# A change to a kernel

A Trainium2 kernel in Tile for eight cores. Each change is traced through the code before it is run; then its result is given, and at the end why.

## The inputs

From the reference program:

~~~python
D_MODEL = 1024
BATCH = 1
SEQ = 256
DEPTH = 1
N_META = 16
CONV_W = D_MODEL // 2
CONV_GROUPS = 8
LRU_W = D_MODEL // 2
LRU_HEADS = 8
D_MIX = CONV_W + LRU_W
D_IN = 2 * CONV_W + 2 * LRU_W
CONV_K = 31
LRU_CONV_K = 4
RG_C = 8.0
N_EXPERTS = 32
TOP_K = 4
D_EXPERT = D_MODEL
SWIGLU_ALPHA = 1.702
SWIGLU_LIMIT = 7.0
NORM_EPS = 1e-6
LN_EPS = 1e-5
kernel_name = "hymba_conformer_rglru_moe_block"
_drawn_inputs = setup_float32
def setup_float32(seed: int = 0) -> dict:
    key = jax.random.key(0)
    ks = jax.random.split(key, 24)
    f32 = jnp.float32
    L = DEPTH
    nrm = lambda k, shape, fan_in: jax.random.normal(k, shape, f32) * (fan_in ** -0.5)
    small = lambda k, shape, s=0.02: jax.random.normal(k, shape, f32) * s
    blk = LRU_W // LRU_HEADS
    u = jax.random.uniform(ks[14], (L, LRU_W), f32, 0.9, 0.999)
    a0 = u ** (1.0 / RG_C)
    lam = jnp.log(a0) - jnp.log1p(-a0)
    return {
        "x": jax.random.normal(ks[0], (BATCH, SEQ, D_MODEL), f32),
        "meta_tokens": jax.random.normal(ks[1], (N_META, D_MODEL), f32),
        "g_mix": 1.0 + small(ks[2], (L, D_MODEL)),
        "w_in": nrm(ks[3], (L, D_MODEL, D_IN), D_MODEL),
        "conv_dw_w": nrm(ks[4], (L, CONV_K, CONV_W), CONV_K),
        "conv_dw_b": small(ks[5], (L, CONV_W)),
        "conv_ln_g": 1.0 + small(ks[6], (L, CONV_W)),
        "conv_ln_b": small(ks[7], (L, CONV_W)),
        "lru_conv_w": nrm(ks[8], (L, LRU_CONV_K, LRU_W), LRU_CONV_K),
        "lru_conv_b": small(ks[9], (L, LRU_W)),
        "lru_wa": nrm(ks[10], (L, LRU_HEADS, blk, blk), blk),
        "lru_ba": small(ks[11], (L, LRU_W)),
        "lru_wx": nrm(ks[12], (L, LRU_HEADS, blk, blk), blk),
        "lru_bx": small(ks[13], (L, LRU_W)),
        "lru_lambda": lam,
        "w_out": nrm(ks[15], (L, D_MIX, D_MODEL), D_MIX),
        "g_ffn": 1.0 + small(ks[16], (L, D_MODEL)),
        "w_router": nrm(ks[17], (L, D_MODEL, N_EXPERTS), D_MODEL),
        "b_router": small(ks[18], (L, N_EXPERTS), 0.01),
        "w_gate_up": nrm(ks[19], (L, N_EXPERTS, D_MODEL, 2 * D_EXPERT), D_MODEL),
        "b_gate_up": small(ks[20], (L, N_EXPERTS, 2 * D_EXPERT)),
        "w_down": nrm(ks[21], (L, N_EXPERTS, D_EXPERT, D_MODEL), D_EXPERT),
        "b_down": small(ks[22], (L, N_EXPERTS, D_MODEL)),
        "g_final": 1.0 + small(ks[23], (D_MODEL,)),
    }
def setup_float32(seed=0):
    import zlib
    import numpy as np
    out = dict(_drawn_inputs(seed))
    spreads = {}
    factors = {'lru_ba': 14.985, 'lru_bx': 10.75, 'b_gate_up': 5.563, 'b_down': 6.398, 'g_final': 8.45}
    for name, (base, spread) in spreads.items():
        noise = np.random.default_rng([zlib.crc32(name.encode()), seed]).standard_normal(out[name].shape)
        drawn = base * np.exp(spread * noise) if base else spread * noise
        out[name] = __import__('jax').numpy.asarray(drawn.astype(out[name].dtype))
    for name, factor in factors.items():
        out[name] = (out[name] * factor).astype(out[name].dtype)
    return out
def setup_inputs():
    return {k: jnp.asarray(v).astype(jnp.bfloat16) for k, v in setup_float32(0).items()}
~~~

## The kernel

This version passes the check below.

~~~python
import concourse.bass as bass
import concourse.tile as tile
from concourse import mybir
A = ("core_a", "core_b", "hbm")
F32 = mybir.dt.float32
BF = mybir.dt.bfloat16
OP = mybir.AluOpType
AF = mybir.ActivationFunctionType
GROUPS = [list(range(8))]
T = 272
NM = 16
C = 64
EXTRA = 256 - C
def input_shard_spec():
    return {
        "conv_dw_w": (None, None, A),
        "conv_dw_b": (None, A),
        "conv_ln_g": (None, A),
        "conv_ln_b": (None, A),
        "lru_conv_w": (None, None, A),
        "lru_conv_b": (None, A),
        "lru_wa": (None, A, None, None),
        "lru_ba": (None, A),
        "lru_wx": (None, A, None, None),
        "lru_bx": (None, A),
        "lru_lambda": (None, A),
        "w_out": (None, None, A),
        "w_router": (None, A, None),
        "w_gate_up": (None, A, None, None),
        "b_gate_up": (None, A, None),
        "w_down": (None, A, None, None),
        "b_down": (None, A, None),
    }
class K:
    pass
def kernel(tc, ins, outs):
    nc = tc.nc
    with (
        tc.sbuf_pool(name="const", bufs=1) as cp,
        tc.sbuf_pool(name="w", bufs=30) as wp,
        tc.psum_pool(name="ps", bufs=8) as pp,
    ):
        body(tc, nc, ins, outs, cp, wp, pp)
def body(tc, nc, ins, outs, cp, wp, pp):
    V, S, G, PE, SP = nc.vector, nc.scalar, nc.gpsimd, nc.tensor, nc.sync
    def sb(name, shape, dt, tag=None):
        return cp.tile(shape, dt, name=name, tag=tag or name)
    def ps(name, shape, dt=F32):
        return pp.tile(shape, dt, name=name, tag="ps")
    pid = SP.partition_id()
    pid_v = V.partition_id()
    warm = sb("warm", [128, 512], BF)
    V.memset(warm[:, 0:128], 1.0)
    V.memset(warm[:, 128:512], 1.0)
    onesf = sb("onesf", [128, 128], F32)
    V.memset(onesf[:], 1.0)
    ones = warm[:, 0:128]
    ident = sb("ident", [128, 128], BF)
    G.affine_select(out=ident[:], in_=ones, pattern=[[-1, 128]], compare_op=OP.is_equal,
                    fill=0.0, base=0, channel_multiplier=1)
    identf = sb("identf", [128, 128], F32)
    G.affine_select(out=identf[:], in_=onesf[:], pattern=[[-1, 128]], compare_op=OP.is_equal,
                    fill=0.0, base=0, channel_multiplier=1)
    ssq = sb("ssq", [128, 3], F32)
    V.memset(ssq[:], 1.0)
    nh = sb("nh", [128, 7], F32)
    V.memset(nh[:, 0:6], -0.5)
    V.memset(nh[:, 6:7], 0.5)
    eps = sb("eps", [128, 1], F32)
    V.memset(eps[:], 1e-6)
    sm = sb("sm", [128, 18], F32)
    V.memset(sm[:, 16:17], 0.0)
    S.activation(sm[:, 17:18], sm[:, 16:17], AF.Tanh)
    def warmup(n):
        wps = ps("wps", [128, 512])
        for _ in range(n):
            PE.matmul(wps[:], lhsT=ones, rhs=warm[:], start=True, stop=True)
    pcb = sb("pcb", [128, 4], BF)
    for n, lo, c in (("lru_lambda", 64, 0), ("lru_conv_b", 64, 1), ("conv_ln_g", 0, 2), ("conv_ln_b", 0, 3), ("lru_ba", 64, 2), ("lru_bx", 64, 3)):
        G.dma_start(out=pcb[lo:lo + 64, c:c + 1], in_=ins[n][0:1, :].rearrange("a c -> c a"))
    lamb = pcb[64:128, 0:1]
    warmup(9)
    xm = sb("xm", [NM, 1024], BF)
    xt = sb("xt", [128, 2, 1024], BF, "t4a")
    x0 = ins["x"][0]
    for i in range(2):
        SP.dma_start(out=xt[:, i, :], in_=x0[i * 128:(i + 1) * 128, :])
    gro = sb("gro", [16, 128], BF)
    SP.dma_start(out=xm[:], in_=ins["meta_tokens"][:, :])
    SP.dma_start(out=gro[0:8, :], in_=ins["g_mix"][0].rearrange("(k p) -> k p", p=128))
    win = sb("win", [128, 8, 2, 128], BF, "t4b")
    w_in = ins["w_in"][0]
    for half, lo, base in ((0, 0, 0), (1, 0, 512), (0, 64, 1024), (1, 64, 1536)):
        SP.dma_start(
            out=win[:, :, half, lo:lo + 64],
            in_=w_in[:, bass.ds(pid * 64 + base, 64)].rearrange("(k p) c -> p k c", p=128),
        )
    wgu = ins["w_gate_up"][0]
    wdn = ins["w_down"][0]
    wt = {}
    wlast = {}
    flight = []
    def stream(key, src, shape=(128, 2048), view=None):
        t = wp.tile([128, 2048], BF, name="w", tag="w")
        dst = t[:] if view is None else view(t)
        bi = SP.dma_start(out=dst, in_=src)
        if len(flight) >= 3:
            tc.add_manual_dep(bi.ins, flight[-3].ins.name,
                              mybir.DependencyInfo(mybir.DependencyClass.Sync, mybir.DependencyReason.DATA),
                              reason="bounded weight queue")
        flight.append(bi)
        wt[key] = t
    def gu(e, k):
        stream(("g", e, k), wgu[e, k * 128:(k + 1) * 128, :])
    vr = sb("vr", [35, 128], BF)
    for n, r, c in (("conv_dw_w", 0, 31), ("lru_conv_w", 31, 4)):
        SP.dma_start(out=vr[r:r + c, :].rearrange("r (u c) -> r u c", u=2), in_=ins[n][0].unsqueeze(1).to_broadcast([c, 2, 64]))
    cdb = sb("cdb", [1, 64], BF)
    SP.dma_start(out=cdb[:], in_=ins["conv_dw_b"][0:1, :])
    for k in range(3):
        gu(0, k)
    wax = sb("wax", [128, 2, 64], BF)
    for q, n in enumerate(("lru_wa", "lru_wx")):
        SP.dma_start(out=wax[64:128, q, :], in_=ins[n][0, 0])
    wo = sb("wo", [128, 8, 128], BF)
    for hh in range(2):
        SP.dma_start(
            out=wo[hh * 64:hh * 64 + 64, :, :],
            in_=ins["w_out"][0, hh * 512:(hh + 1) * 512, :].rearrange("(r p) c -> p r c", p=64),
        )
    for k in range(3, 6):
        gu(0, k)
    for e in range(4):
        for k in range(8):
            if (e, k) >= (0, 6):
                gu(e, k)
    for b in range(4):
        for e in range(4):
            src = wdn[e, :, b * 256:(b + 1) * 256].rearrange("(f p) n -> p f n", p=128)
            if (b, e) == (3, 3):
                for f0, f1 in ((0, 4), (4, 7), (7, 8)):
                    stream(("d", e, b, f0), src[:, f0:f1, :],
                           view=lambda t: t[:, 0:(f1 - f0) * 256].rearrange("p (f n) -> p f n", f=f1 - f0))
                    for f in range(f0, f1):
                        wlast[f] = wt["d", e, b, f0][:, (f - f0) * 256:(f - f0 + 1) * 256]
            else:
                stream(("d", e, b), src, view=lambda t: t[:].rearrange("p (f n) -> p f n", f=8))
    gmp = ps("gmp", [128, 8])
    PE.matmul(gmp[:], lhsT=gro[0:8, :], rhs=ident[0:8, 0:8], start=True, stop=True)
    gmf = sb("gmf", [128, 8], F32)
    S.activation(gmf[:], gmp[:], AF.Copy)
    H = slice(64, 128)
    lam = lamb
    S.activation(sm[H, 0:1], lam, AF.Abs)
    S.activation(sm[H, 1:2], sm[H, 0:1], AF.Exp, scale=-1.0)
    G.tensor_scalar(out=sm[H, 2:3], in0=sm[H, 1:2], scalar1=1.0, scalar2=None, op0=OP.add)
    S.activation(sm[H, 3:4], sm[H, 2:3], AF.Ln)
    G.tensor_scalar(out=sm[H, 4:5], in0=sm[H, 2:3], scalar1=1.0, scalar2=None, op0=OP.subtract)
    G.tensor_scalar(out=sm[H, 5:6], in0=sm[H, 4:5], scalar1=1e-30, scalar2=None, op0=OP.max)
    V.reciprocal(sm[H, 5:6], sm[H, 5:6])
    G.tensor_tensor(out=sm[H, 5:6], in0=sm[H, 5:6], in1=sm[H, 1:2], op=OP.mult)
    G.tensor_tensor(out=sm[H, 5:6], in0=sm[H, 5:6], in1=sm[H, 3:4], op=OP.mult)
    G.tensor_scalar(out=sm[H, 6:7], in0=sm[H, 4:5], scalar1=0.0, scalar2=None, op0=OP.is_equal)
    G.tensor_tensor(out=sm[H, 6:7], in0=sm[H, 6:7], in1=sm[H, 1:2], op=OP.mult)
    G.tensor_tensor(out=sm[H, 5:6], in0=sm[H, 5:6], in1=sm[H, 6:7], op=OP.add)
    G.tensor_scalar(out=sm[H, 7:8], in0=lam, scalar1=-1.0, scalar2=0.0, op0=OP.mult, op1=OP.max)
    G.tensor_tensor(out=sm[H, 5:6], in0=sm[H, 5:6], in1=sm[H, 7:8], op=OP.add)
    G.tensor_scalar(out=sm[H, 8:9], in0=sm[H, 5:6], scalar1=-4.0, scalar2=None, op0=OP.mult)
    G.tensor_scalar(out=sm[H, 9:10], in0=sm[H, 5:6], scalar1=4.0, scalar2=None, op0=OP.mult)
    junk = sb("junk", [128, 1024], BF)
    xmj = sb("xmj", [128, 1024], BF, "dg")
    V.scalar_tensor_tensor(out=xmj[:], in0=xt[:, 0, :], scalar=1.0, in1=xt[:, 0, :], op0=OP.mult, op1=OP.mult, accum_out=ssq[:, 0:1])
    S.activation(junk[:], xt[:, 1, :], AF.Square, accum_out=ssq[:, 1:2])
    V.scalar_tensor_tensor(out=xmj[0:NM, :], in0=xm[:], scalar=1.0, in1=xm[:], op0=OP.mult, op1=OP.mult, accum_out=ssq[0:NM, 2:3])
    rst = sb("rst", [128, 3], F32)
    V.tensor_scalar(out=rst[:], in0=ssq[:], scalar1=1.0 / 1024, scalar2=1e-6, op0=OP.mult, op1=OP.add)
    G.tensor_tensor(out=rst[:], in0=rst[:], in1=nh[:, 0:3], op=OP.pow)
    Lo = slice(0, 64)
    identh = sb("identh", [128, 64], F32)
    V.tensor_scalar(out=identh[0:64, :], in0=identf[0:64, 0:64], scalar1=0.5, scalar2=None, op0=OP.mult)
    V.tensor_scalar(out=identh[64:128, :], in0=identf[64:128, 64:128], scalar1=0.5, scalar2=None, op0=OP.mult)
    xhl = sb("xhl", [128, 2, 8, T], BF, "t8")
    xh, xl = xhl[:, 0, :, :], xhl[:, 1, :, :]
    pz = [ps("pz0", [128, T]), ps("pz1", [128, T])]
    def zstep(k):
        for q, xx in enumerate((xh, xl)):
            for h in (1, 0):
                PE.matmul(pz[h][:], lhsT=win[:, k, h, :], rhs=xx[:, k, :], start=(k == 0 and q == 0), stop=(k == 7 and q == 1))
    for k in range(8):
        tp = ps("tp", [128, T], BF)
        PE.transpose(tp[:, 0:NM], xm[:, k * 128:(k + 1) * 128], ident[0:NM, 0:NM])
        for i in range(2):
            PE.transpose(tp[:, NM + i * 128:NM + (i + 1) * 128], xt[:, i, k * 128:(k + 1) * 128], ident[:])
        S.activation(xh[:, k, :], tp[:], AF.Copy, scale=gmf[:, k:k + 1])
        V.scalar_tensor_tensor(out=xl[:, k, :], in0=tp[:], scalar=gmf[:, k:k + 1], in1=xh[:, k, :],
                               op0=OP.mult, op1=OP.subtract)
        if k == 3:
            pvp = ps("pvp", [128, 35])
            PE.matmul(pvp[:], lhsT=vr[:], rhs=ident[0:35, 0:35], start=True, stop=True)
            pv = sb("pv", [128, 35], F32)
            S.activation(pv[:], pvp[:], AF.Copy)
            dg = sb("dg", [128, 31, 64], BF)
            for eng, j0, j1 in ((G, 0, 14), (V, 14, 23), (V, 23, 31)):
                eng.tensor_tensor(
                    out=dg[:, j0:j1, :],
                    in0=identh[:].unsqueeze(1).to_broadcast([128, j1 - j0, 64]),
                    in1=pv[:, j0:j1].unsqueeze(2).to_broadcast([128, j1 - j0, 64]),
                    op=OP.mult,
                )
            G.tensor_scalar(out=sm[H, 10:12], in0=pcb[H, 2:4], scalar1=0.5, scalar2=None, op0=OP.mult)
            G.tensor_scalar(out=sm[Lo, 12:14], in0=pcb[Lo, 2:4], scalar1=0.5, scalar2=None, op0=OP.mult)
            G.tensor_copy(sm[H, 16:17], pcb[H, 1:2])
        if k >= 3:
            zstep(k - 3)
    G.dma_start(out=gro[8:16, :], in_=ins["g_ffn"][0].rearrange("(k p) -> k p", p=128))
    wr = sb("wr", [128, 32], BF)
    G.dma_start(out=wr[:], in_=ins["w_router"][0])
    brt = sb("brt", [1, 32], BF)
    G.dma_start(out=brt[:], in_=ins["b_router"][0:1, :])
    bgu = sb("bgu", [8, 4, 256], BF)
    G.dma_start(out=bgu[:], in_=ins["b_gate_up"][0].rearrange("e (t n) -> t e n", t=8))
    bd = sb("bd", [4, 1024], BF)
    G.dma_start(out=bd[:], in_=ins["b_down"][0])
    gfin = sb("gfin", [128, 256], BF)
    gv = ins["g_final"][:].rearrange("(b n) -> b n", b=4)
    for b in range(4):
        G.dma_start(out=gfin[b * 32:(b + 1) * 32, :], in_=gv[b:b + 1, :].to_broadcast([32, 256]))
    trif = sb("trif", [128, 128], F32, "tf")
    G.affine_select(out=trif[:], in_=onesf[:], pattern=[[1, 128]], compare_op=OP.is_gt,
                    fill=0.0, base=0, channel_multiplier=-1)
    tri = sb("tri", [128, 128], BF)
    G.tensor_copy(tri[:], trif[:])
    blk = sb("blk", [128, 128], F32)
    id32 = sb("id32", [128, 32], F32)
    G.tensor_copy(id32[0:32, :], identf[0:32, 0:32])
    for u in range(1, 4):
        G.tensor_copy(id32[u * 32:u * 32 + 32, :], identf[u * 32:u * 32 + 32, u * 32:u * 32 + 32])
    G.tensor_copy(blk[:].rearrange("p (u v) -> p u v", u=4), id32[:].unsqueeze(1).to_broadcast([128, 4, 32]))
    d8f = sb("d8f", [8, 8, C], F32, "tf")
    G.memset(d8f[:], 1.0)
    G.affine_select(out=d8f[:], in_=d8f[:], pattern=[[-1, 8], [0, C]], compare_op=OP.is_equal,
                    fill=0.0, base=0, channel_multiplier=1)
    d8 = sb("d8", [8, 8 * C], BF)
    G.tensor_copy(d8[:], d8f[:].rearrange("p a b -> p (a b)"))
    iot = sb("iot", [128, C], BF)
    G.iota(iot[:], pattern=[[1, C]], base=0, channel_multiplier=0, allow_small_or_imprecise_dtypes=True)
    zw = sb("zw", [128, 256], BF)
    G.memset(zw[:], 0.0)
    zf = sb("zf", [128, 16], F32)
    V.tensor_reduce(out=zf[:], in_=identf[:].rearrange("p (u v) -> p v u", v=16), axis=mybir.AxisListType.X, op=OP.add)
    V.tensor_copy(zw[:, 128:144], zf[:])
    e0 = sb("e0", [128, 8], F32)
    G.memset(e0[:], 0.0)
    G.memset(e0[:, 0:1], 1.0)
    rbp = ps("rbp", [128, T])
    dr = sb("dr", [128, 3, 128], F32)
    for i in range(3):
        n = 128 if i < 2 else NM
        V.tensor_scalar(out=dr[0:n, i, 0:n], in0=identf[0:n, 0:n], scalar1=rst[0:n, i:i + 1], scalar2=None, op0=OP.mult)
        dst = rbp[:, NM + i * 128:NM + (i + 1) * 128] if i < 2 else rbp[:, 0:NM]
        PE.matmul(dst, lhsT=onesf[0:n, :], rhs=dr[0:n, i, 0:n], start=True, stop=True)
    rb = sb("rb", [128, T], F32)
    V.tensor_copy(rb[:], rbp[:])
    for k in range(5, 8):
        zstep(k)
    za = sb("za", [128, 3 + T], F32)
    V.memset(za[:, 0:3], 0.0)
    zb = sb("zb", [128, T], F32)
    V.tensor_tensor(out=zb[:], in0=pz[1][:], in1=rb[:], op=OP.mult)
    V.tensor_tensor(out=za[:, 3:], in0=pz[0][:], in1=rb[:], op=OP.mult)
    th = sb("th", [64, T], F32)
    S.activation(th[:], zb[Lo, :], AF.Tanh, scale=0.5)
    uc = sb("uc", [64, T], F32)
    V.scalar_tensor_tensor(out=uc[:], in0=th[:], scalar=1.0, in1=za[Lo, 3:], op0=OP.add, op1=OP.mult)
    uhl = sb("uhl", [128, 14 + T], BF)
    V.memset(uhl[:, 0:14], 0.0)
    V.tensor_copy(uhl[Lo, 14:], uc[:])
    V.tensor_tensor(out=uhl[H, 14:], in0=uc[:], in1=uhl[Lo, 14:], op=OP.subtract)
    cv = [ps("cv0", [128, 64]), ps("cv1", [128, 64])]
    for i in range(2):
        PE.matmul(cv[i][:], lhsT=ones[0:1, :], rhs=cdb[:], start=True, stop=False)
        for j in range(31):
            PE.matmul(cv[i][:], lhsT=uhl[:, 128 * i + j:128 * i + j + 128], rhs=dg[:, j, :], start=False, stop=(j == 30))
    st = sb("st", [128, 2, 6], F32)
    for i in range(2):
        V.bn_stats(st[:, i, :], cv[i][:])
    sta = sb("sta", [128, 8, 12], F32)
    with tc.collective(replica_groups=GROUPS, shared_outs=[sta[:]], sems=1) as cc:
        inc = cc.remote_dma_broadcast_einops(sta[:], st[:].rearrange("p a b -> p (a b)"), remote_sem=cc.sems[0], repeat="R p f -> S p R f")
        cc.wait_inc(cc.sems[0], inc, acquire=[sta[:]])
    g1 = sb("g1", [128, T], F32)
    S.activation(g1[H, :], zb[H, :], AF.Square)
    V.tensor_scalar(out=g1[H, :], in0=g1[H, :], scalar1=0.044715, scalar2=1.0, op0=OP.mult, op1=OP.add)
    V.tensor_tensor(out=g1[H, :], in0=g1[H, :], in1=zb[H, :], op=OP.mult)
    S.activation(g1[H, :], g1[H, :], AF.Tanh, scale=0.7978845608028654)
    V.scalar_tensor_tensor(out=g1[H, :], in0=g1[H, :], scalar=1.0, in1=zb[H, :], op0=OP.add, op1=OP.mult)
    lf = sb("lf", [128, T], F32)
    V.tensor_scalar(out=lf[H, :], in0=za[H, 0:T], scalar1=pv[H, 31:32], scalar2=sm[H, 16:17], op0=OP.mult, op1=OP.add)
    for j in range(1, 4):
        V.scalar_tensor_tensor(out=lf[H, :], in0=za[H, j:j + T], scalar=pv[H, 31 + j:32 + j], in1=lf[H, :], op0=OP.mult, op1=OP.add)
    lhl = sb("lhl", [128, 2, T], BF)
    V.tensor_copy(lhl[H, 0, :], lf[H, :])
    V.tensor_tensor(out=lhl[H, 1, :], in0=lf[H, :], in1=lhl[H, 0, :], op=OP.subtract)
    pg = [ps("pg0", [128, T]), ps("pg1", [128, T])]
    for q in range(2):
        for v in range(2):
            PE.matmul(pg[q][H, :], lhsT=wax[H, q, :], rhs=lhl[H, v, :], start=(v == 0), stop=(v == 1))
    tr_ = sb("tr_", [128, T], F32, "th")
    ti_ = sb("ti_", [128, T], F32, "uc")
    S.activation(tr_[H, :], pg[0][H, :], AF.Tanh, scale=0.5, bias=sm[H, 10:11])
    S.activation(ti_[H, :], pg[1][H, :], AF.Tanh, scale=0.5, bias=sm[H, 11:12])
    aa = sb("aa", [128, T], F32, "rb")
    S.activation(aa[H, :], tr_[H, :], AF.Exp, scale=sm[H, 8:9], bias=sm[H, 8:9])
    tl = sb("tl", [128, T], F32)
    S.activation(tl[H, :], tr_[H, :], AF.Tanh, scale=sm[H, 9:10], bias=sm[H, 9:10])
    a2 = sb("a2", [128, T], F32)
    V.tensor_tensor(out=a2[H, :], in0=aa[H, :], in1=aa[H, :], op=OP.mult)
    V.scalar_tensor_tensor(out=a2[H, :], in0=a2[H, :], scalar=1.0, in1=tl[H, :], op0=OP.add, op1=OP.mult)
    V.memset(a2[H, 0:1], 1.0)
    S.activation(a2[H, :], a2[H, :], AF.Sqrt)
    mv = sb("mv", [128, 2, 2], F32)
    lr = sb("lr", [128, 2], F32)
    for i in range(2):
        V.bn_aggr(mv[:, i, :], sta[:, :, i * 6:(i + 1) * 6])
    V.tensor_scalar(out=lr[:], in0=mv[:, :, 1], scalar1=1e-5, scalar2=None, op0=OP.add)
    G.tensor_tensor(out=lr[:], in0=lr[:], in1=nh[:, 0:2], op=OP.pow)
    xn = sb("xn", [128, 2, 64], F32)
    xnp = ps("xnp", [64, 256])
    for i in range(2):
        xn_i = V.tensor_scalar(out=xn[:, i, :], in0=cv[i][:], scalar1=mv[:, i, 0:1], scalar2=lr[:, i:i + 1], op0=OP.subtract, op1=OP.mult)
        PE.transpose(xnp[:, i * 128:(i + 1) * 128], xn[:, i, :], identf[:])
    mix = sb("mix", [128, 2, 256], BF)
    st_ = sb("st_", [64, 256], F32)
    sv_ = sb("sv_", [64, 256], F32)
    S.activation(st_[:], xnp[:], AF.Tanh, scale=sm[Lo, 12:13], bias=sm[Lo, 13:14])
    V.tensor_scalar(out=sv_[:], in0=xnp[:], scalar1=sm[Lo, 12:13], scalar2=sm[Lo, 13:14], op0=OP.mult, op1=OP.add)
    V.scalar_tensor_tensor(out=sv_[:], in0=st_[:], scalar=1.0, in1=sv_[:], op0=OP.add, op1=OP.mult)
    V.tensor_copy(mix[Lo, 0, :], sv_[:])
    V.tensor_tensor(out=mix[Lo, 1, :], in0=sv_[:], in1=mix[Lo, 0, :], op=OP.subtract)
    V.scalar_tensor_tensor(out=ti_[H, :], in0=ti_[H, :], scalar=1.0, in1=lf[H, :], op0=OP.add, op1=OP.mult)
    scan_i = V.tensor_tensor(out=ti_[H, :], in0=ti_[H, :], in1=a2[H, :], op=OP.mult)
    tc.add_manual_dep(scan_i.ins, xn_i.ins.name, mybir.DependencyInfo(mybir.DependencyClass.NoSync, mybir.DependencyReason.DATA), reason="layer norm first")
    hs = sb("hs", [128, T], F32, "za")
    V.tensor_tensor_scan(hs[H, :], aa[H, :], ti_[H, :], initial=0.0, op0=OP.mult, op1=OP.add)
    V.scalar_tensor_tensor(out=hs[H, NM:], in0=hs[H, NM:], scalar=0.25, in1=g1[H, NM:], op0=OP.mult, op1=OP.mult)
    V.tensor_copy(mix[H, 0, :], hs[H, NM:])
    V.tensor_tensor(out=mix[H, 1, :], in0=hs[H, NM:], in1=mix[H, 0, :], op=OP.subtract)
    ev = sb("ev", [128, 8, 512], BF, "t8")
    with tc.collective(replica_groups=GROUPS, shared_outs=[ev[:]], sems=1) as cc:
        inc = cc.remote_dma_broadcast_einops(ev[:], mix[:].rearrange("p a b -> p (a b)"), remote_sem=cc.sems[0], repeat="R p f -> S p R f")
        cc.wait_inc(cc.sems[0], inc, acquire=[ev[:]])
    is0 = sb("is0", [128, 1], F32)
    V.tensor_copy(is0[:], e0[:, bass.ds(pid_v, 1)])
    gfp = ps("gfp", [128, 16])
    PE.matmul(gfp[:], lhsT=gro[:], rhs=ident[0:16, 0:16], start=True, stop=True)
    gff = sb("gff", [128, 8], F32)
    V.tensor_copy(gff[:], gfp[:, 8:16])
    V.tensor_copy(sm[:, 14:15], gff[:, bass.ds(pid_v, 1)])
    wrg = sb("wrg", [128, 32], F32)
    V.tensor_scalar(out=wrg[:], in0=wr[:], scalar1=sm[:, 14:15], scalar2=None, op0=OP.mult)
    bdb = sb("bdb", [128, 2, 1024], BF)
    for pr in range(2):
        for b in range(2):
            bp = ps("bp", [128, 512])
            PE.matmul(bp[:], lhsT=d8[0:4, pr * 128:(pr + 1) * 128], rhs=bd[:, b * 512:(b + 1) * 512], start=True, stop=True)
            S.activation(bdb[:, pr, b * 512:(b + 1) * 512], bp[:], AF.Copy)
    brp = ps("brp", [128, 32])
    PE.matmul(brp[:], lhsT=ones[0:1, :], rhs=brt[:], start=True, stop=True)
    brb = sb("brb", [128, 32], F32)
    V.tensor_copy(brb[:], brp[:])
    xs = sb("xs", [128, 2, 128], BF)
    V.tensor_copy(xs[:], xt[:, :, bass.ds(pid_v * 128, 128)])
    warmup(20)
    hTp = ps("hTp", [128, 256])
    for i in range(2):
        PE.matmul(hTp[:, i * 128:(i + 1) * 128], lhsT=xs[:, i, :], rhs=ident[:], start=(i == 0), stop=False, skip_group_check=True)
    for r in range(8):
        for q in range(2):
            PE.matmul(hTp[:], lhsT=wo[:, r, :], rhs=ev[:, r, q * 256:(q + 1) * 256], start=False, stop=(r == 7 and q == 1), skip_group_check=True)
    hT = sb("hT", [128, 2, 128], F32)
    hTv = hTp[:].rearrange("p (S i a) -> p i S a", i=2, a=16)
    S.activation(hT[:, 0, :].rearrange("p (S a) -> p S a", a=16), hTv[:, 0], AF.Copy)
    V.tensor_copy(hT[:, 1, :].rearrange("p (S a) -> p S a", a=16), hTv[:, 1])
    pk = sb("pk", [128, 66], F32)
    hb = sb("hb", [128, 256], BF)
    lgp = ps("lgp", [128, 64])
    for i in range(2):
        hp = ps("hp", [128, 128])
        PE.transpose(hp[:], hT[:, i, :], identf[:])
        S.activation(junk[:, 0:128], hp[:], AF.Square, accum_out=pk[:, 64 + i:65 + i])
        V.tensor_copy(hb[:, i * 128:(i + 1) * 128], hp[:])
    for i in range(2):
        PE.matmul(lgp[:, i * 32:(i + 1) * 32], lhsT=hT[:, i, :], rhs=wrg[:], start=True, stop=True)
    V.tensor_copy(pk[:, 0:64], lgp[:])
    epk = sb("epk", [128, 8, 66], F32, "xm")
    hall = sb("hall", [128, 8, 256], BF, "t4b")
    with tc.collective(replica_groups=GROUPS, shared_outs=[epk[:], hall[:]], sems=2) as cc:
        inc0 = cc.remote_dma_broadcast_einops(epk[:], pk[:], remote_sem=cc.sems[0], repeat="R p f -> S p R f")
        inc1 = cc.remote_dma_broadcast_einops(hall[:], hb[:], remote_sem=cc.sems[1], repeat="R p f -> S p R f")
        cc.wait_inc(cc.sems[0], inc0, acquire=[epk[:]])
        lgs = sb("lgs", [128, 2], F32)
        V.tensor_reduce(out=lgs[:], in_=epk[:, :, 64:66].rearrange("p r f -> p f r"), axis=mybir.AxisListType.X, op=OP.add)
        rr = sb("rr", [128, 2], F32)
        V.tensor_scalar(out=rr[:], in0=lgs[:], scalar1=1.0 / 1024, scalar2=1e-6, op0=OP.mult, op1=OP.add)
        G.tensor_tensor(out=rr[:], in0=rr[:], in1=nh[:, 0:2], op=OP.pow)
        cc.wait_inc(cc.sems[1], inc1, acquire=[hall[:]])
    lg = sb("lg", [128, 64], F32)
    V.tensor_reduce(out=lg[:], in_=epk[:, :, 0:64].rearrange("p r f -> p f r"), axis=mybir.AxisListType.X, op=OP.add)
    m8 = sb("m8", [128, 2, 8], F32)
    rm = sb("rm", [128, 2, 32], F32)
    ex = sb("ex", [128, 2, 32], F32)
    gt = sb("gt", [128, 2, 32], F32)
    gs = sb("gs", [128, 2], F32)
    nm = sb("nm", [128, 2], F32)
    for i in range(2):
        L = lg[:, i * 32:(i + 1) * 32]
        V.scalar_tensor_tensor(out=L, in0=L, scalar=rr[:, i:i + 1], in1=brb[:], op0=OP.mult, op1=OP.add)
        V.max(m8[:, i, :], L)
        V.tensor_scalar(out=nm[:, i:i + 1], in0=m8[:, i, 0:1], scalar1=-1.0, scalar2=None, op0=OP.mult)
        S.activation(ex[:, i, :], L, AF.Exp, bias=nm[:, i:i + 1])
        V.memset(m8[:, i, 4:8], 3.0e38)
        V.match_replace(out=rm[:, i, :], in_to_replace=m8[:, i, :], in_values=L, imm_value=-3.0e38)
        V.tensor_tensor(out=rm[:, i, :], in0=rm[:, i, :], in1=L, op=OP.not_equal)
        V.tensor_tensor(out=ex[:, i, :], in0=ex[:, i, :], in1=rm[:, i, :], op=OP.mult)
        V.tensor_reduce(out=gs[:, i:i + 1], in_=ex[:, i, :], axis=mybir.AxisListType.X, op=OP.add)
    V.reciprocal(gs[:], gs[:])
    msk = sb("msk", [128, 2, 4], BF)
    gat = sb("gat", [128, 2, 4], F32)
    for i in range(2):
        V.tensor_copy(msk[:, i, :], rm[:, i, bass.ds(pid_v * 4, 4)])
        V.tensor_scalar(out=gat[:, i, :], in0=ex[:, i, bass.ds(pid_v * 4, 4)], scalar1=gs[:, i:i + 1], scalar2=None, op0=OP.mult)
    posp = ps("posp", [128, 12])
    PE.matmul(posp[:, 0:4], lhsT=tri[:], rhs=msk[:, 0, :], start=True, stop=True, skip_group_check=True)
    PE.matmul(posp[:, 4:8], lhsT=ones[:], rhs=msk[:, 0, :], start=True, stop=False, skip_group_check=True)
    PE.matmul(posp[:, 4:8], lhsT=tri[:], rhs=msk[:, 1, :], start=False, stop=True, skip_group_check=True)
    pos = sb("pos", [128, 8], BF)
    posf = sb("posf", [128, 8], F32)
    V.tensor_scalar(out=posf[:], in0=msk[:].rearrange("p a b -> p (a b)"), scalar1=-1000.0, scalar2=1000.0, op0=OP.mult, op1=OP.add)
    V.tensor_tensor(out=pos[:], in0=posf[:], in1=posp[:, 0:8], op=OP.add)
    eq = sb("eq", [128, 2, 4 * C], BF)
    sel = sb("sel", [128, 2, 4 * C], BF)
    sg = sb("sg", [128, 2, 4 * C], BF)
    for i in range(2):
        V.tensor_tensor(out=eq[:, i, :].rearrange("p (e s) -> p e s", e=4), in0=iot[:].unsqueeze(1).to_broadcast([128, 4, C]),
                        in1=pos[:, i * 4:i * 4 + 4].unsqueeze(2).to_broadcast([128, 4, C]), op=OP.is_equal)
        V.tensor_scalar(out=sel[:, i, :], in0=eq[:, i, :], scalar1=rr[:, i:i + 1], scalar2=None, op0=OP.mult)
    xg = sb("xg", [128, 8, 4 * C], BF, "t4a")
    for k in range(8):
        gp = ps("gp", [128, 4 * C])
        for i in range(2):
            PE.matmul(gp[:], lhsT=hall[:, k, i * 128:(i + 1) * 128], rhs=sel[:, i, :], start=(i == 0), stop=(i == 1))
        if k % 2:
            S.activation(xg[:, k, :], gp[:], AF.Copy, scale=gff[:, k:k + 1])
        else:
            V.tensor_scalar(out=xg[:, k, :], in0=gp[:], scalar1=gff[:, k:k + 1], scalar2=None, op0=OP.mult)
    PE.matmul(posp[:, 8:12], lhsT=ones[:], rhs=msk[:, 0, :], start=True, stop=False, skip_group_check=True)
    PE.matmul(posp[:, 8:12], lhsT=ones[:], rhs=msk[:, 1, :], start=False, stop=True, skip_group_check=True)
    cnt = sb("cnt", [128, 1], mybir.dt.int32)
    V.tensor_reduce(out=cnt[:], in_=posp[:, 8:12], axis=mybir.AxisListType.X, op=OP.max)
    gat_b = sb("gat_b", [128, 2, 4], BF)
    V.tensor_copy(gat_b[:], gat[:])
    for i in range(2):
        G.tensor_tensor(out=sg[:, i, :].rearrange("p (e s) -> p e s", e=4), in0=eq[:, i, :].rearrange("p (e s) -> p e s", e=4),
                        in1=gat_b[:, i, :].unsqueeze(2).to_broadcast([128, 4, C]), op=OP.mult)
    sgT = sb("sgT", [128, 2, 256], BF)
    for pr in range(2):
        for i in range(2):
            tp2 = ps("tp2", [128, 128], BF)
            PE.transpose(tp2[:], sg[:, i, pr * 128:(pr + 1) * 128], ident[:])
            S.activation(sgT[:, pr, i * 128:(i + 1) * 128], tp2[:], AF.Copy)
    hbase = sb("hbase", [128, 8, 256], BF, "t8")
    for r in range(4):
        S.activation(hbase[:, 2 * r:2 * r + 2, :], hall[:, 2 * r:2 * r + 2, :], AF.Copy, scale=is0[:])
    n_max = nc.values_load(cnt[0:1, 0:1], min_val=0, max_val=256)
    with tc.If(n_max > C):
        overflow(tc, nc, sb, ps, ident, d8, pos, rr, gat_b, hall, gff, hbase, bgu, bd, wgu, wdn)
    act = [sb(f"act{e}", [128, 8 * C], BF) for e in range(4)]
    for e in range(4):
        pgl = [ps("pgl", [128, 8 * C]), ps("pln", [128, 8 * C])]
        for q in range(2):
            PE.matmul(pgl[q][:], lhsT=bgu[:, e, :].rearrange("t (f two) -> t f two", two=2)[:, :, q], rhs=d8[:], start=True, stop=False, skip_group_check=True)
        for k in range(8):
            w = wt["g", e, k][:].rearrange("p (t f two) -> p t f two", t=8, two=2)
            for q in range(2):
                for t in range(8):
                    PE.matmul(pgl[q][:, t * C:(t + 1) * C], lhsT=w[:, t, :, q], rhs=xg[:, k, e * C:(e + 1) * C],
                              start=False, stop=(k == 7), skip_group_check=True)
        gg = cp.tile([128, 8 * C], BF, name="gg", tag="gg", bufs=2)
        ll = cp.tile([128, 8 * C], BF, name="ll", tag="ll", bufs=2)
        tt = cp.tile([128, 8 * C], BF, name="tt", tag="tt", bufs=2)
        V.tensor_scalar(out=gg[:], in0=pgl[0][:], scalar1=7.0, scalar2=0.5, op0=OP.min, op1=OP.mult)
        S.activation(tt[:], gg[:], AF.Tanh, scale=1.702)
        V.tensor_scalar(out=ll[:], in0=pgl[1][:], scalar1=7.0, scalar2=-7.0, op0=OP.min, op1=OP.max)
        V.scalar_tensor_tensor(out=gg[:], in0=ll[:], scalar=1.0, in1=gg[:], op0=OP.add, op1=OP.mult)
        V.scalar_tensor_tensor(out=act[e][:], in0=tt[:], scalar=1.0, in1=gg[:], op0=OP.add, op1=OP.mult)
    S.activation(sm[:, 15:16], act[3][:, 0:1], AF.Abs)
    S.activation(sm[:, 15:16], sm[:, 15:16], AF.Sqrt)
    NB = 4
    W = 1024 // NB
    rcv = sb("rcv", [128, NB, 2, W], BF, "dg")
    fin = sb("fin", [128, 8, W], BF, "t4a")
    ob = sb("ob", [128, W], BF)
    with tc.collective(replica_groups=GROUPS, shared_outs=[rcv[:], fin[:]], sems=2 * NB) as cc:
        for b in range(NB):
            yb = cp.tile([128, 2, W], BF, name="yb", tag="yb", bufs=NB)
            y = [ps("y0", [128, W]), ps("y1", [128, W])]
            last = b == NB - 1
            hres = [hbase[:, 2 * b:2 * b + 2, i * 128:(i + 1) * 128] for i in range(2)]
            if last:
                for i in range(2):
                    PE.matmul(y[i][:], lhsT=ident[:], rhs=hres[i], start=True, stop=False)
            for pr in range(2):
                dp = ps("dp", [128, W])
                order = [(f, u) for u in range(2) for f in range(8)] if last and pr == 1 else [(f, u) for f in range(8) for u in range(2)]
                for f, u in order:
                    e = 2 * pr + u
                    if ("d", e, b) in wt:
                        w = wt["d", e, b][:, f * W:(f + 1) * W]
                    else:
                        w = wlast[f]
                    PE.matmul(dp[u * 64:u * 64 + 64, :], lhsT=act[e][:, f * C:(f + 1) * C], rhs=w, start=(f == 0), stop=(f == 7))
                od = cp.tile([128, W], BF, name="od", tag="od", bufs=2)
                V.tensor_tensor(out=od[:], in0=dp[:], in1=bdb[:, pr, b * W:(b + 1) * W], op=OP.add)
                for i in range(2):
                    PE.matmul(y[i][:], lhsT=sgT[:, pr, i * 128:(i + 1) * 128], rhs=od[:], start=(pr == 0 and not last), stop=(pr == 1))
            if last:
                V.tensor_copy(yb[:, 0, :], y[0][:])
                S.activation(yb[:, 1, :], y[1][:], AF.Copy)
            else:
                for i in range(2):
                    V.tensor_tensor(out=yb[:, i, :].rearrange("p (u c) -> p u c", u=2), in0=y[i][:].rearrange("p (u c) -> p u c", u=2), in1=hres[i], op=OP.add)
            inc = cc.remote_dma_broadcast_einops(rcv[:, b], yb[:], remote_sem=cc.sems[b], rearrange="R (S a) i n -> S (R a) i n", sizes={"a": 16})
            cc.wait_inc(cc.sems[b], inc, acquire=[rcv[:, b]])
        yr = ps("yr", [128, W])
        for b in range(NB):
            for i in range(2):
                o = 128 - (b * 32 + i * 16)
                PE.matmul(yr[:], lhsT=zw[:, o:o + 128], rhs=rcv[:, b, i, :], start=(b == 0 and i == 0), stop=(b == NB - 1 and i == 1))
        fs = sb("fs", [128, 1], F32)
        S.activation(junk[:, 0:W], yr[:], AF.Square, accum_out=fs[:])
        fp = ps("fp", [128, 1])
        PE.matmul(fp[:], lhsT=blk[:], rhs=fs[:], start=True, stop=True)
        fr = sb("fr", [128, 1], F32)
        yg = sb("yg", [128, W], F32)
        V.tensor_tensor(out=yg[:], in0=yr[:], in1=gfin[:], op=OP.mult)
        S.activation(fr[:], fp[:], AF.Sqrt, scale=1.0 / 1024, bias=eps[:])
        V.reciprocal(fr[:], fr[:])
        V.tensor_scalar(out=ob[:], in0=yg[:], scalar1=fr[:], scalar2=None, op0=OP.mult)
        for b in range(NB):
            P = slice(b * 32, (b + 1) * 32)
            inc = cc.remote_dma_broadcast_einops(fin[P], ob[P, :], remote_sem=cc.sems[NB + b], repeat="R p f -> S p R f")
            cc.wait_inc(cc.sems[NB + b], inc, acquire=[fin[P]])
    o = outs[0][0].rearrange("(S q) (b n) -> b q S n", S=8, b=NB)
    for b in range(NB):
        (SP if b % 2 else S).dma_start(out=o[b], in_=fin[b * 32:(b + 1) * 32, :, :])
def overflow(tc, nc, sb, ps, ident, d8, pos, rr, gat_b, hall, gff, hbase, bgu, bd, wgu, wdn):
    V, S, G, PE = nc.vector, nc.scalar, nc.gpsimd, nc.tensor
    N = EXTRA
    parts = [(m, min(128, N - m)) for m in range(0, N, 128)]
    iof = sb("iof", [128, N], BF, "zb")
    eqo = sb("eqo", [128, 2, N], BF, "a2")
    slo = sb("slo", [128, 2, N], BF, "tl")
    sgo = sb("sgo", [128, 2, N], BF, "lf")
    xgo = sb("xgo", [128, 8, N], BF, "wo")
    sgt = sb("sgt", [128, len(parts), 256], BF, "g1")
    aco = sb("aco", [128, 8, N], BF, "tf")
    pe = sb("pe", [128, 2, 2], BF, "pe")
    gg = sb("ogg", [128, N], BF, "st_")
    ll = sb("oll", [128, N], BF, "sv_")
    tt = sb("ott", [128, N], BF, "mix")
    dx = sb("dx", [128, 3, 256], BF, "dr")
    bg1, dt, od = dx[0:8, 0, :], dx[0:8, 1, 0:N], dx[:, 2, :]
    db = sb("db", [4, 384], BF, "db")
    de, bd1 = db[:, 0:128], db[:, 128:384]
    bank = [ps(f"o{i}", [128, 512]) for i in range(4)]
    w = sb("wfo", [128, 8, 256], BF, "dg")
    G.iota(iof[:], pattern=[[1, N]], base=C, channel_multiplier=0, allow_small_or_imprecise_dtypes=True)
    pos2 = pos[:].rearrange("p (i e) -> p i e", i=2)
    with tc.For_i(0, 4) as e:
        V.tensor_copy(pe[:, :, 0:1], pos2[:, :, bass.ds(e, 1)])
        V.tensor_copy(pe[:, :, 1:2], gat_b[:, :, bass.ds(e, 1)])
        V.tensor_copy(bg1, bgu[:, bass.ds(e, 1), :].rearrange("t o n -> t (o n)"))
        V.tensor_copy(de.rearrange("t (u s) -> t u s", s=64), d8[0:4, bass.ds(e * C, 64)].unsqueeze(1).to_broadcast([4, 2, 64]))
        for i in range(2):
            V.tensor_tensor(out=eqo[:, i, :], in0=iof[:], in1=pe[:, i, 0:1].to_broadcast([128, N]), op=OP.is_equal)
            V.tensor_scalar(out=slo[:, i, :], in0=eqo[:, i, :], scalar1=rr[:, i:i + 1], scalar2=None, op0=OP.mult)
            V.tensor_tensor(out=sgo[:, i, :], in0=eqo[:, i, :], in1=pe[:, i, 1:2].to_broadcast([128, N]), op=OP.mult)
        for k in range(8):
            gp = bank[k % 4][:, 0:N]
            for i in range(2):
                PE.matmul(gp, lhsT=hall[:, k, i * 128:(i + 1) * 128], rhs=slo[:, i, :], start=(i == 0), stop=(i == 1))
            V.tensor_scalar(out=xgo[:, k, :], in0=gp, scalar1=gff[:, k:k + 1], scalar2=None, op0=OP.mult)
        for j, (m, n) in enumerate(parts):
            tp = bank[j]
            for i in range(2):
                PE.matmul(tp[0:n, i * 128:(i + 1) * 128], lhsT=sgo[:, i, m:m + n], rhs=ident[:], start=True, stop=True)
            V.tensor_copy(sgt[0:n, j, :], tp[0:n, 0:256])
        with tc.For_i(0, 8) as t:
            G.dma_start(out=w[:], in_=wgu[bass.ds(e, 1), :, bass.ds(t * 256, 256)].rearrange("o (k p) n -> p (o k) n", p=128))
            V.tensor_copy(dt.rearrange("t (u s) -> t u s", s=64), d8[:, bass.ds(t * C, 64)].unsqueeze(1).to_broadcast([8, N // 64, 64]))
            pgl = [bank[0][:, 0:N], bank[1][:, 0:N]]
            for q in range(2):
                PE.matmul(pgl[q], lhsT=bg1.rearrange("t (f two) -> t f two", two=2)[:, :, q], rhs=dt, start=True, stop=False)
                for k in range(8):
                    PE.matmul(pgl[q], lhsT=w[:, k, :].rearrange("p (f two) -> p f two", two=2)[:, :, q], rhs=xgo[:, k, :], start=False, stop=(k == 7))
            V.tensor_scalar(out=gg[:], in0=pgl[0], scalar1=7.0, scalar2=0.5, op0=OP.min, op1=OP.mult)
            S.activation(tt[:], gg[:], AF.Tanh, scale=1.702)
            V.tensor_scalar(out=ll[:], in0=pgl[1], scalar1=7.0, scalar2=-7.0, op0=OP.min, op1=OP.max)
            V.scalar_tensor_tensor(out=gg[:], in0=ll[:], scalar=1.0, in1=gg[:], op0=OP.add, op1=OP.mult)
            V.scalar_tensor_tensor(out=aco[:, bass.ds(t, 1), :].rearrange("p o n -> p (o n)"), in0=tt[:], scalar=1.0, in1=gg[:], op0=OP.add, op1=OP.mult)
        with tc.For_i(0, 4) as b:
            G.dma_start(out=w[:], in_=wdn[bass.ds(e, 1), :, bass.ds(b * 256, 256)].rearrange("o (f p) n -> p (o f) n", p=128))
            V.tensor_copy(bd1, bd[:, bass.ds(b * 256, 256)])
            y = [bank[0][:, 0:256], bank[1][:, 0:256]]
            for j, (m, n) in enumerate(parts):
                dp = bank[2 + j][:, 0:256]
                PE.matmul(dp[0:n, :], lhsT=de[:, 0:n], rhs=bd1, start=True, stop=False)
                for f in range(8):
                    PE.matmul(dp[0:n, :], lhsT=aco[:, f, m:m + n], rhs=w[:, f, :], start=False, stop=(f == 7))
                V.tensor_copy(od[0:n, :], dp[0:n, :])
                for i in range(2):
                    PE.matmul(y[i], lhsT=sgt[0:n, j, i * 128:(i + 1) * 128], rhs=od[0:n, :], start=(j == 0), stop=(j == len(parts) - 1))
            for i in range(2):
                h = hbase[:, bass.ds(2 * b, 2), i * 128:(i + 1) * 128]
                V.tensor_tensor(out=h, in0=h, in1=y[i].rearrange("p (u c) -> p u c", u=2), op=OP.add)
~~~

## The check

Each version is built for the chip and then run in the instruction-level simulator with its race detector on. The run must end, and the outputs must be finite and agree with the reference within bounds. A version can fail by a data race, a semaphore race, a deadlock, NaN or inf, wrong values, a read of memory that it has not written, or a refusal by the build. The simulator fills memory that was never written with NaN and refuses most reads of bytes that still belong to an earlier tile. Tile gives a tile its slot at its first write; tiles of one tag take their slots in the order in which the code first writes them, while other ready work may be reordered; a deadlock over slots is found when the kernel is built.

## Change 1, to the kernel above

~~~diff
--- before.py
+++ after.py
@@ -47,6 +47,14 @@
         return cp.tile(shape, dt, name=name, tag=tag or name)
     def ps(name, shape, dt=F32):
         return pp.tile(shape, dt, name=name, tag="ps")
+    xm = sb("xm", [NM, 1024], BF)
+    xt = sb("xt", [128, 2, 1024], BF, "t4a")
+    x0 = ins["x"][0]
+    gro = sb("gro", [16, 128], BF)
+    for i in range(2):
+        S.dma_start(out=xt[:, i, :], in_=x0[i * 128:(i + 1) * 128, :])
+    S.dma_start(out=xm[:], in_=ins["meta_tokens"][:, :])
+    S.dma_start(out=gro[0:8, :], in_=ins["g_mix"][0].rearrange("(k p) -> k p", p=128))
     pid = SP.partition_id()
     pid_v = V.partition_id()
     warm = sb("warm", [128, 512], BF)
@@ -80,14 +88,6 @@
         G.dma_start(out=pcb[lo:lo + 64, c:c + 1], in_=ins[n][0:1, :].rearrange("a c -> c a"))
     lamb = pcb[64:128, 0:1]
     warmup(9)
-    xm = sb("xm", [NM, 1024], BF)
-    xt = sb("xt", [128, 2, 1024], BF, "t4a")
-    x0 = ins["x"][0]
-    for i in range(2):
-        SP.dma_start(out=xt[:, i, :], in_=x0[i * 128:(i + 1) * 128, :])
-    gro = sb("gro", [16, 128], BF)
-    SP.dma_start(out=xm[:], in_=ins["meta_tokens"][:, :])
-    SP.dma_start(out=gro[0:8, :], in_=ins["g_mix"][0].rearrange("(k p) -> k p", p=128))
     win = sb("win", [128, 8, 2, 128], BF, "t4b")
     w_in = ins["w_in"][0]
     for half, lo, base in ((0, 0, 0), (1, 0, 512), (0, 64, 1024), (1, 64, 1536)):
@@ -149,33 +149,8 @@
     PE.matmul(gmp[:], lhsT=gro[0:8, :], rhs=ident[0:8, 0:8], start=True, stop=True)
     gmf = sb("gmf", [128, 8], F32)
     S.activation(gmf[:], gmp[:], AF.Copy)
+    Lo = slice(0, 64)
     H = slice(64, 128)
-    lam = lamb
-    S.activation(sm[H, 0:1], lam, AF.Abs)
-    S.activation(sm[H, 1:2], sm[H, 0:1], AF.Exp, scale=-1.0)
-    G.tensor_scalar(out=sm[H, 2:3], in0=sm[H, 1:2], scalar1=1.0, scalar2=None, op0=OP.add)
-    S.activation(sm[H, 3:4], sm[H, 2:3], AF.Ln)
-    G.tensor_scalar(out=sm[H, 4:5], in0=sm[H, 2:3], scalar1=1.0, scalar2=None, op0=OP.subtract)
-    G.tensor_scalar(out=sm[H, 5:6], in0=sm[H, 4:5], scalar1=1e-30, scalar2=None, op0=OP.max)
-    V.reciprocal(sm[H, 5:6], sm[H, 5:6])
-    G.tensor_tensor(out=sm[H, 5:6], in0=sm[H, 5:6], in1=sm[H, 1:2], op=OP.mult)
-    G.tensor_tensor(out=sm[H, 5:6], in0=sm[H, 5:6], in1=sm[H, 3:4], op=OP.mult)
-    G.tensor_scalar(out=sm[H, 6:7], in0=sm[H, 4:5], scalar1=0.0, scalar2=None, op0=OP.is_equal)
-    G.tensor_tensor(out=sm[H, 6:7], in0=sm[H, 6:7], in1=sm[H, 1:2], op=OP.mult)
-    G.tensor_tensor(out=sm[H, 5:6], in0=sm[H, 5:6], in1=sm[H, 6:7], op=OP.add)
-    G.tensor_scalar(out=sm[H, 7:8], in0=lam, scalar1=-1.0, scalar2=0.0, op0=OP.mult, op1=OP.max)
-    G.tensor_tensor(out=sm[H, 5:6], in0=sm[H, 5:6], in1=sm[H, 7:8], op=OP.add)
-    G.tensor_scalar(out=sm[H, 8:9], in0=sm[H, 5:6], scalar1=-4.0, scalar2=None, op0=OP.mult)
-    G.tensor_scalar(out=sm[H, 9:10], in0=sm[H, 5:6], scalar1=4.0, scalar2=None, op0=OP.mult)
-    junk = sb("junk", [128, 1024], BF)
-    xmj = sb("xmj", [128, 1024], BF, "dg")
-    V.scalar_tensor_tensor(out=xmj[:], in0=xt[:, 0, :], scalar=1.0, in1=xt[:, 0, :], op0=OP.mult, op1=OP.mult, accum_out=ssq[:, 0:1])
-    S.activation(junk[:], xt[:, 1, :], AF.Square, accum_out=ssq[:, 1:2])
-    V.scalar_tensor_tensor(out=xmj[0:NM, :], in0=xm[:], scalar=1.0, in1=xm[:], op0=OP.mult, op1=OP.mult, accum_out=ssq[0:NM, 2:3])
-    rst = sb("rst", [128, 3], F32)
-    V.tensor_scalar(out=rst[:], in0=ssq[:], scalar1=1.0 / 1024, scalar2=1e-6, op0=OP.mult, op1=OP.add)
-    G.tensor_tensor(out=rst[:], in0=rst[:], in1=nh[:, 0:3], op=OP.pow)
-    Lo = slice(0, 64)
     identh = sb("identh", [128, 64], F32)
     V.tensor_scalar(out=identh[0:64, :], in0=identf[0:64, 0:64], scalar1=0.5, scalar2=None, op0=OP.mult)
     V.tensor_scalar(out=identh[64:128, :], in0=identf[64:128, 64:128], scalar1=0.5, scalar2=None, op0=OP.mult)
@@ -212,6 +187,31 @@
             G.tensor_copy(sm[H, 16:17], pcb[H, 1:2])
         if k >= 3:
             zstep(k - 3)
+    junk = sb("junk", [128, 1024], BF)
+    xmj = sb("xmj", [128, 1024], BF, "dg")
+    V.scalar_tensor_tensor(out=xmj[:], in0=xt[:, 0, :], scalar=1.0, in1=xt[:, 0, :], op0=OP.mult, op1=OP.mult, accum_out=ssq[:, 0:1])
+    S.activation(junk[:], xt[:, 1, :], AF.Square, accum_out=ssq[:, 1:2])
+    V.scalar_tensor_tensor(out=xmj[0:NM, :], in0=xm[:], scalar=1.0, in1=xm[:], op0=OP.mult, op1=OP.mult, accum_out=ssq[0:NM, 2:3])
+    rst = sb("rst", [128, 3], F32)
+    V.tensor_scalar(out=rst[:], in0=ssq[:], scalar1=1.0 / 1024, scalar2=1e-6, op0=OP.mult, op1=OP.add)
+    G.tensor_tensor(out=rst[:], in0=rst[:], in1=nh[:, 0:3], op=OP.pow)
+    lam = lamb
+    S.activation(sm[H, 0:1], lam, AF.Abs)
+    S.activation(sm[H, 1:2], sm[H, 0:1], AF.Exp, scale=-1.0)
+    G.tensor_scalar(out=sm[H, 2:3], in0=sm[H, 1:2], scalar1=1.0, scalar2=None, op0=OP.add)
+    S.activation(sm[H, 3:4], sm[H, 2:3], AF.Ln)
+    G.tensor_scalar(out=sm[H, 4:5], in0=sm[H, 2:3], scalar1=1.0, scalar2=None, op0=OP.subtract)
+    G.tensor_scalar(out=sm[H, 5:6], in0=sm[H, 4:5], scalar1=1e-30, scalar2=None, op0=OP.max)
+    V.reciprocal(sm[H, 5:6], sm[H, 5:6])
+    G.tensor_tensor(out=sm[H, 5:6], in0=sm[H, 5:6], in1=sm[H, 1:2], op=OP.mult)
+    G.tensor_tensor(out=sm[H, 5:6], in0=sm[H, 5:6], in1=sm[H, 3:4], op=OP.mult)
+    G.tensor_scalar(out=sm[H, 6:7], in0=sm[H, 4:5], scalar1=0.0, scalar2=None, op0=OP.is_equal)
+    G.tensor_tensor(out=sm[H, 6:7], in0=sm[H, 6:7], in1=sm[H, 1:2], op=OP.mult)
+    G.tensor_tensor(out=sm[H, 5:6], in0=sm[H, 5:6], in1=sm[H, 6:7], op=OP.add)
+    G.tensor_scalar(out=sm[H, 7:8], in0=lam, scalar1=-1.0, scalar2=0.0, op0=OP.mult, op1=OP.max)
+    G.tensor_tensor(out=sm[H, 5:6], in0=sm[H, 5:6], in1=sm[H, 7:8], op=OP.add)
+    G.tensor_scalar(out=sm[H, 8:9], in0=sm[H, 5:6], scalar1=-4.0, scalar2=None, op0=OP.mult)
+    G.tensor_scalar(out=sm[H, 9:10], in0=sm[H, 5:6], scalar1=4.0, scalar2=None, op0=OP.mult)
     G.dma_start(out=gro[8:16, :], in_=ins["g_ffn"][0].rearrange("(k p) -> k p", p=128))
     wr = sb("wr", [128, 32], BF)
     G.dma_start(out=wr[:], in_=ins["w_router"][0])
~~~

### Trace

1. Diff, in order.
 - Hunk 1 adds, right after `def ps`, the tiles `xm`, `xt` (tag "t4a"), `x0` and `gro`, with four loads issued on `S` (ACT queue) in place of `SP`.
 - Hunk 2 removes the same tiles and loads after `warmup(9)`.
 - Hunk 3 puts `Lo` beside `H`, and removes the lambda chain on `sm[H, 0:10]`, the `junk`/`xmj` sum of squares and `rst` from before the transposes.
 - Hunk 4 puts these back after the `for k in range(8)` loop, squares first and lambda second. `xmj` carries tag "dg", pool "const", `bufs=1`.

2. Moved loads. Do they use anything not yet defined? They use `sb`, `ins`, `S` and `NM`, all bound above. Destinations are SBUF, with no cast or transpose: `xt[:, i, :]` is 128 x 1024 bf16, `gro[0:8, :]` is 8 x 128. The Trainium skill's DMA page says ACT issues hardware-generated DMAs like SP, so the queue is legal. Readers (`PE.transpose` of `xm` and `xt`, the `gmp` matmul) are waited by tracked dependencies on those tiles. Closed.

3. Names. `H` is used in the k == 3 block (`sm[H, 10:12]`), as is `Lo` (`sm[Lo, 12:14]`); both are now set before `identh`. Outside hunk 4, `rst` is first read in the `dr` loop, after it. `junk` is next used at `S.activation(junk[:, 0:128], ...)`, later still. Every name is bound before use.

4. Lambda chain. Its outputs `sm[H, 8:9]` and `sm[H, 9:10]` are read by the `aa` and `tl` activations, long after the new place. Does it collide with the k == 3 writes? Those touch columns 10:12, 12:14 and 16:17; the chain touches 0:10. `lam` reads `pcb[64:128, 0:1]`, loaded at the top. Disjoint, and values unchanged.

5. Tag "dg", one slot. Writers in the printed order before the change: `xmj`, then `dg`, then `rcv` (with `wfo` in overflow before it). After the change the loop runs k = 0, 1, 2 with no "dg" tile; at k = 3 `dg = sb("dg", [128, 31, 64], BF)` is written by the three `eng.tensor_tensor` calls, so `dg` takes the slot. k = 4..7 add only transposes and `zstep`. Then `xmj` is first written by `V.scalar_tensor_tensor(out=xmj[:], ...)`, second in tag order.

6. When can `dg` give the slot up? A release depends on all accessors of the tile. The last accessors are `PE.matmul(cv[i][:], lhsT=uhl[...], rhs=dg[:, j, :], ...)` for i = 0, 1 and j = 0..30, 62 matmuls, standing after hunk 4 in the code. So the `xmj` write must wait for all 62.

7. Can those 62 run without `xmj`? Backward, line by line:
 - the matmuls read `uhl`, written from `uc`;
 - `uc` reads `th` and `za[Lo, 3:]`; `th` reads `zb`;
 - `zb` and `za` are `pz` times `rb`;
 - `rb` copies `rbp`, whose matmuls read `dr`;
 - `dr` is `identf` scaled by `rst[0:n, i:i + 1]`;
 - `rst` reads all of `ssq`;
 - `ssq[:, 0:1]` is the `accum_out` of the very instruction that writes `xmj[:]`, and `ssq[0:NM, 2:3]` of the next one.
 So the write of `xmj` waits for `dg`'s readers, and these wait for the write of `xmj`.

8. Could reordering escape? Could `xmj` take the slot ahead of `dg`, since its inputs `xt` and `xm` arrive early? Tiles of one tag are first written in code order, so `dg` holds the slot first. Is there a second slot? `cp` has `bufs=1` and `sb` passes no `bufs`. Neither opens a way out.

9. Other tags. `xt` in "t4a" is now read by the squares after the loop, still before `xg` and well ahead of its write; "t8" and "t4b" orders are unchanged. PSUM: the squares use no bank. `gmp`, `pz0`, `pz1`, `tp` and `pvp` keep their order. Nothing more arises there.

10. Weighing. The loads and the lambda chain are harmless. The cycle over the single "dg" slot, `xmj` -> release of `dg` -> conv matmuls -> `uhl` -> `rb` -> `rst` -> `ssq` -> `xmj`, holds on every schedule and precedes any execution, so the expected end is a slot deadlock reported when the kernel is built.

Verdict before the run: it deadlocks (chance of passing: 3 in 100).

### Result

The version deadlocked.

~~~text
concourse.bass_interp.DeadlockException: Deadlock detected!
Tile xmj_356 (needed by I-357, InstTensorScalarPtr from kernel.py::192) is waiting for a slot of tag 'dg' of pool 'const' (bufs=1); all of that tag's slots are held by dg_304.
Tile w_226 (needed by I-227, InstDMACopy from kernel.py::106) is waiting for a slot of tag 'w' (without tag= or offset=, a tile's tag is its name) of pool 'w' (bufs=30); all of that tag's slots are held by w_160, w_162, w_164, w_172, w_174, w_176, w_178, w_180, w_182, w_184, w_186, w_188, w_190, w_192, w_194, w_196, w_198, w_200, w_202, w_204, w_206, w_208, w_210, w_212, w_214, w_216, w_218, w_220, w_222, w_224.
If the tiles on a line above must be live at the same time, raise bufs= for their tag or give some of them another tag.
Core 0, ins I-229, InstDMACopy from kernel.py::106 deadlocked waiting for instruction I-227, InstDMACopy from kernel.py::106 to start in instruction I-229
Core 0, ins I-231, InstDMACopy from kernel.py::106 deadlocked waiting for instruction I-229, InstDMACopy from kernel.py::106 to start in instruction I-231
Core 0, ins I-239, InstDMACopy from kernel.py::106 deadlocked waiting for instruction I-237, InstDMACopy from concourse/kernel
~~~

## Trying a fix

Steps 5 to 8 found it: `xmj_356`, needed by I-357 at line 192, waits for the one 'dg' slot held by dg_304. The `w_226` line likely follows. A repair needs a square destination outside 'dg'; `junk` has the shape and costs no space.

~~~diff
--- before.py
+++ after.py
@@ -189,8 +189,7 @@
             zstep(k - 3)
     junk = sb("junk", [128, 1024], BF)
-    xmj = sb("xmj", [128, 1024], BF, "dg")
-    V.scalar_tensor_tensor(out=xmj[:], in0=xt[:, 0, :], scalar=1.0, in1=xt[:, 0, :], op0=OP.mult, op1=OP.mult, accum_out=ssq[:, 0:1])
+    V.scalar_tensor_tensor(out=junk[:], in0=xt[:, 0, :], scalar=1.0, in1=xt[:, 0, :], op0=OP.mult, op1=OP.mult, accum_out=ssq[:, 0:1])
     S.activation(junk[:], xt[:, 1, :], AF.Square, accum_out=ssq[:, 1:2])
-    V.scalar_tensor_tensor(out=xmj[0:NM, :], in0=xm[:], scalar=1.0, in1=xm[:], op0=OP.mult, op1=OP.mult, accum_out=ssq[0:NM, 2:3])
+    V.scalar_tensor_tensor(out=junk[0:NM, :], in0=xm[:], scalar=1.0, in1=xm[:], op0=OP.mult, op1=OP.mult, accum_out=ssq[0:NM, 2:3])
     rst = sb("rst", [128, 3], F32)
     V.tensor_scalar(out=rst[:], in0=ssq[:], scalar1=1.0 / 1024, scalar2=1e-6, op0=OP.mult, op1=OP.add)
~~~

With `xmj` gone, `ssq` needs no 'dg' slot, so `rst`, `rb`, `uhl` and the convolution can finish and free `dg` for `rcv`. `junk` is only a discarded output: its three square writes now wait for one another across VectorE and ScalarE, which Tile orders, and its values are never read. No space is added and PSUM order stays. The remaining risk is a second fault behind the deadlock, such as one from the moved loads, and it looks small. Chance of passing: 92 in 100.

The patched version passed the check.

The run confirms that the patched version passes the check, with the moved loads and the lambda chain in place; it was not run on a chip. The patch cures the fault by taking the squares out of tag "dg". It gives up an overlap: the ScalarE square and the VectorE squares now write the same `junk` bytes and are ordered one after another. A destination outside "dg" is not the only possible repair, as the try implies: with the squares back above the loop, `xmj` would again be first in the tag. That variant was not run.

## Why change 1 failed

The rule that decides is the stated slot order: tiles of one tag are first written in code order, and a single slot comes back only after the last access of the tile that holds it. The order of the first writes comes from the statement of the check; the release is Tile's, which makes it depend on every access of the tile. The deadlock report bears out that `xmj` waits for the slot that `dg` holds. Before the change, the squares stood above the `for k in range(8)` loop, so `xmj` was written first, and nothing that finished it depended on `dg`.

On a chip. The build stops while the instructions are being ordered, so no program exists and nothing reaches a chip.

The trace in hindsight. Step 7 decided it, and steps 5, 6 and 8 supplied the slot order, the last readers and the single slot; on these points they hold. Step 1 lists `x0` among the tiles, but it is a view of the input `x`. Step 5 is inexact in saying that k = 4..7 add only transposes and `zstep`: they also write `xh` and `xl`, which carry tag "t8" and not "dg". The trace did not foresee the message's line on tag "w", which fits as a consequence: the matmuls that would free the weight tiles lie downstream of the blocked work. The moved loads and the lambda chain, cleared in steps 2 and 4, are kept by the patched version, which passed. The trace named no second fault, and the run showed none.

To carry over. When a change alters the order in which tiles that must share a slot are first written, check whether any access of the tile that now comes first depends, directly or through other work, on an instruction that needs the later tile, side outputs such as `accum_out` included.
